# A change to a kernel

A Trainium2 kernel in raw Bass. Each change is traced through the code before it is run; then its result is given, and at the end why.

## The inputs

From the reference program:

~~~python
D_MODEL = 1024
BATCH = 1
SEQ = 512
DEPTH = 2
CHUNK = 64
HEAD_DIM = 64
GROUP_WIDTH = D_MODEL // 4
N_HEADS = GROUP_WIDTH // HEAD_DIM
ROPE_THETA = 10000.0
NEG_INF = -1e30
A_PREV_CHUNKS = 8
REL_CLIP = 128
MLA_NOPE_DIM = HEAD_DIM
MLA_ROPE_DIM = HEAD_DIM // 2
MLA_V_DIM = HEAD_DIM
MLA_Q_RANK = 192
MLA_KV_RANK = 128
Q_BLOCK = 128
SWA_WINDOW = 128
SWA_PREV_CHUNKS = SWA_WINDOW // CHUNK
SWA_KV_HEADS = 2
MEM_LEN = 256
MEM_HEADS = 4
SPLIT_WIDTHS = (
    GROUP_WIDTH, GROUP_WIDTH, GROUP_WIDTH, GROUP_WIDTH,
    MLA_Q_RANK, MLA_KV_RANK, MLA_ROPE_DIM, GROUP_WIDTH,
    GROUP_WIDTH, SWA_KV_HEADS * HEAD_DIM, SWA_KV_HEADS * HEAD_DIM, GROUP_WIDTH,
    GROUP_WIDTH, GROUP_WIDTH,
)
PROJ_WIDTH = sum(SPLIT_WIDTHS)
MIX_WIDTH = D_MODEL
FOURIER_WIDTH = MIX_WIDTH // 2
N_HEADS_2 = (MIX_WIDTH - FOURIER_WIDTH) // HEAD_DIM
N_KV_HEADS = 2
KV_GROUP = N_HEADS_2 // N_KV_HEADS
WINDOW = 128
BLOCK = 128
D_FF = 2816
CONV_WIDTH = 3
EPS = 1e-6
def setup_inputs(seed=0):
    out = dict(first_inputs(seed))
    for name, value in second_inputs(seed + 1).items():
        if name != "x":
            out[name + "_2"] = value
    return out
def setup_inputs(seed=0):
    import zlib
    import numpy as np
    out = dict(_drawn_inputs(seed))
    spreads = {}
    factors = {'rel_bias': 5.623,
     'mla_q_norm': 8.0,
     'w_uq': 2.736,
     'mla_kv_norm': 8.0,
     'swa_sinks': 8.0,
     'norm1_2': 3.302,
     'b_fourier_2': 3.193,
     'q_norm_2': 7.105,
     'k_norm_2': 7.786,
     'sink_2': 8.0,
     'g_fourier_out_2': 6.106,
     'g_attn_out_2': 5.27,
     'norm2_2': 5.481,
     'conv_b_2': 5.363}
    for name, (base, spread) in spreads.items():
        noise = np.random.default_rng([zlib.crc32(name.encode()), seed]).standard_normal(out[name].shape)
        drawn = base * np.exp(spread * noise) if base else spread * noise
        out[name] = __import__('jax').numpy.asarray(drawn.astype(out[name].dtype))
    for name, factor in factors.items():
        out[name] = (out[name] * factor).astype(out[name].dtype)
    return out
~~~

## The kernel

This version passes the check below. Parts that the changes do not touch are left out, as marked.

~~~python
from contextlib import ExitStack
import numpy as np
import concourse.bass as bass
from concourse import mybir
ALU = mybir.AluOpType
ACT = mybir.ActivationFunctionType
AX = mybir.AxisListType
F32 = mybir.dt.float32
F32R = mybir.dt.float32r
I32 = mybir.dt.int32
P = 128
DEPTH = 2
TOK = 512
DM = 1024
KD = DM // P
TT = TOK // P
# ... lines 17 to 23 stand in the diff
PITCH = SLOT + 48
LINES = 256
W_PHASE = 192
FOLDED = 256
SIN_COLS, EDGE_ROW = 2 * SEQF, 2 * SEQF + 2 * FOLDED
FOLD_COLS = 2 * TOK
UP_WIDTH = 2 * KD * P
HALF_SLOT = KD * P
ALPHA = (2.0 * DEPTH) ** 0.25
NEG = -1e30
RING = 4
# ... lines 35 to 41 stand in the diff
    return 2 * k if l == 0 and k < 2 else l * B1_CHUNKS + 2 + k
def b2_chunk(l, k):
    return B2_FIRST + l * B2_CHUNKS + k
def segments():
# ... lines 46 to 48 left out
    segs = [(c, end - c, SLOT, "mixed", c, by_act, pieces) for (c, by_act, pieces), (end, _, _) in zip(marks, marks[1:])]
    for l in range(DEPTH):
        if l:
            row = b2_chunk(0, 12) + 12 * (l - 1)
            segs.append((b2_chunk(l, 0), 2, SLOT, "mixed", row, True, 1))
            segs.append((b2_chunk(l, 2), 5, SLOT, "mixed", row + 2, True, PIECES))
# ... lines 55 to 68 stand in the diff
CHUNK_CQ, CHUNK_CV, CHUNK_U, CHUNK_CG, CHUNK_BG = 8, 9, 10, 11, 12
OUT_ORDER = [0, 1, 6, 7, 4, 5, 2, 3]
# ... lines 71 to 98 left out
def ring_plan():
    plan, uses, at, places = {}, [0] * 8, [0], [0]
    def take(*names, banks=range(RING)):
        for name in names:
            b = banks[at[0] % len(banks)]
            take_on(b, name)
            at[0] += 1
    def take_on(b, name):
        plan[name] = (places[0], b, uses[b])
        places[0] += 1
        uses[b] += 1
# ... lines 110 to 112 left out
        n, left = 0, list(units)
# ... lines 114 to 142 left out
    for l in range(DEPTH):
# ... lines 144 to 151 left out
        for b, name in ((2 + l, ("hms", l)), (0, ("u", l, 0, 0)), (3 - l, ("tv2", l)), (5, ("hmt", l)), (1, ("u", l, 1, 0)), (4, ("k_bc", l))):
            take_on(b, name)
        interleave(pairs_block2(l), fourier_units(l), 2)
        for b, name in ((2, ("yf_bc", l)), (3, ("ya_ms", l)), (4, ("ya_bc", l))):
# ... lines 156 to 168 stand in the diff
    def add(name, n):
        nonlocal at
        cols[name] = (at, n)
# ... lines 172 to 183 left out
def keys_of(branch, qt):
# ... lines 185 to 187 left out
    last = min(TT - 1, qt + 1) if branch == "W" else qt
# ... lines 189 to 191 left out
    for pair, heads, tile in groups:
# ... lines 193 to 217 left out
def build(nc, dram, out):
# ... lines 219 to 221 left out
    with ctx:
        base = -(-nc.sbuf_base // 64) * 64
        at = [base]
        def place(name, shape, dt, offset=None, phase=None):
            size = int(np.prod(shape[1:])) * 4
            if phase is not None:
                at[0] += (phase - at[0]) % LINES
            where = at[0] if offset is None else offset
            if offset is None:
                at[0] += -(-size // 32) * 32
            return nc.alloc_sbuf_tensor_at(name, shape, dt, offset=where)
        w_hi = place("w_hi", [P, 2, PITCH], F32R, phase=W_PHASE)
        pad = at[0] - 4 * (PITCH + PITCH - SLOT)
        w_stage = place("w_stage", [P, 2, SLOT], F32, at[0] - 4 * (PITCH - SLOT))
        at[0] += 4 * (2 * SLOT - (PITCH - SLOT))
        w_lo = place("w_lo", [P, 2, PITCH], F32R, phase=W_PHASE)
        at[0] -= 4 * (PITCH - SLOT)
        xt = place("xt", [P, KD, TOK], F32)
# ... lines 240 to 257 stand in the diff
        row_sum = place("row_sum", [P, 2, 8], F32, pad + 64)
        row_inv = place("row_inv", [P, 2, 8], F32, pad + 128)
# ... lines 260 to 265 left out
        union = at[0]
# ... lines 267 to 286 left out
        mix_l = place("mix_l", [P, KD, TOK], F32R, union + 16384)
        u_h, u_l = place1("u_h", [P, TT, TOK], F32R), place1("u_l", [P, TT, TOK], F32R)
        a_h, a_l = place1("a_h", [P, 4, SEQF], F32R), place1("a_l", [P, 4, SEQF], F32R)
# ... lines 290 to 303 stand in the diff
            return (probs[:, 0, :], probs[:, 1, :], probs[:, 2, :], w_fold[:, 0:TOK], w_fold[:, TOK:2 * TOK])[t]
        def V(name, k=0, n=1, rows=slice(0, P)):
            c0 = vec_cols[name][0] + k
            return vec[rows, c0:c0 + n]
        banks = [ctx.enter_context(nc.psum_tensor(f"ring{i}", [P, 512], F32)) for i in range(RING)]
        s_bank = [ctx.enter_context(nc.psum_tensor(f"scores{i}", [P, 512], F32)) for i in range(2)]
        o_bank = [ctx.enter_context(nc.psum_tensor(f"outs{i}", [P, 512], F32)) for i in range(2)]
        banks += s_bank + o_bank
        sems = {}
        def S(name):
            if name not in sems:
                sems[name] = ctx.enter_context(nc.semaphore(name))
            return sems[name]
        class Chain:
            def __init__(self, eng, name):
                self.eng, self.sem, self.n, self.i, self.per = eng, S(name), 0, None, 0
            def step(self, ins):
                self.n += 1
                ins.then_inc(self.sem, 1)
                self.eng.wait_ge(self.sem, self.n if self.i is None else self.i * self.per + self.n)
            def enter(self, i, per):
                self.i, self.per, self.first = i, per, self.n
            def leave(self, times):
                assert self.n - self.first == self.per, (self.n - self.first, self.per)
                self.n = self.first + self.per * times
                self.i = None
        def bank(name):
            return banks[ring[name][1]]
        def wait_full(eng, name, i=None, per=0):
            v = ring[name][0] + 1
            eng.wait_ge(S("ring_full"), v if i is None else i * per + v)
        def freed(name):
            return S(f"ring_freed{ring[name][1]}")
        def wait_taken(eng, name, i=None, per=0):
            v = ring[name][2] + 1
            eng.wait_ge(freed(name), v if i is None else i * per + v)
# ... lines 340 to 385 left out
        def _(sp):
# ... lines 387 to 390 left out
            def swaps_behind(c):
                for l in range(DEPTH):
# ... lines 393 to 411 left out
                    if c == b2_chunk(l, 4):
                        for t in (2, 3):
                            wait_taken(sp, ("q", l, t))
                        swap_halves(g[:, 2:4, :], q2[:, 2:4, :], slice(0, P), 32, "q_swapped1")
                        wait_taken(sp, ("k", l))
                        swap_halves(g[:, 4, :], k2[:, :], slice(0, P), 32, "k_swapped")
# ... lines 418 to 424 stand in the diff
                    load_constants()
                if kind == "mixed":
                    swaps_behind(chunk(0))
            def load_constants():
                sp.dma_start(vec[:, :], dram["vec"]).then_inc(S("vec_loaded"), 16)
# ... lines 430 to 432 left out
                sp.dma_start(masks[:, :, :], dram["masks"]).then_inc(S("const_loaded"), 16)
                sp.dma_start(convw[:, :, :, :], dram["convw"]).then_inc(S("const_loaded"), 16)
                sp.dma_start(bias_r[:, :, :], bass.AP(dram["relb"].tensor, 1, [[1, P], [BIAS_ROW, 4], [1, TOK]])).then_inc(S("bias_loaded"), 16)
            stream_loop(sp, load, written_out=True)
# ... lines 437 to 443 stand in the diff
                        pool.wait_ge(S("w_used"), chunk(-1))
                    for n in range(pieces):
                        cols = slice(n * width // pieces, (n + 1) * width // pieces)
                        ins = nc.gpsimd.tensor_tensor(w_hi[:, slot, cols], w_stage[:, slot, cols],
# ... lines 448 to 452 left out
                if by_act == "fold":
                    source, width = w_fold, 2 * FOLD_COLS
                    pool.wait_ge(S(f"w_landed{slot}"), use(0) * 16 + 16)
                    for n in range(pieces):
                        first = n % (pieces // 2) * 2 * FOLD_COLS // pieces
                        cols = slice(first, first + 2 * FOLD_COLS // pieces)
                        mirrored = slice(FOLD_COLS + first, FOLD_COLS + first + 2 * FOLD_COLS // pieces)
                        ins = nc.gpsimd.tensor_tensor(w_fold[:, mirrored if 2 * n >= pieces else cols], w_stage[:, slot, cols],
# ... lines 461 to 467 left out
                for n in range(pieces):
                    cols = slice(n * width // pieces, (n + 1) * width // pieces)
                    ins = nc.gpsimd.tensor_tensor(w_lo[:, slot, cols], source[:, cols], w_hi[:, slot, cols].bitcast(F32), ALU.subtract)
# ... lines 471 to 475 left out
        def _(pe):
            used = [False]
            def begin_chunk(c, by_halves=False):
                if by_halves:
                    pe.wait_ge(S("half_split"), c)
                else:
                    pe.wait_ge(S("w_split"), c + 1)
                used[0] = not isinstance(c, int) or c >= 1
            def mm(o, lhs, rhs, start, stop, last=False):
                ins = nc.tensor.matmul(o, lhs, rhs, start=start, stop=stop, skip_group_check=True)
                if last:
                    ins.then_inc(S("ring_full"), 1)
                elif used[0]:
                    ins.then_inc(S("w_used"), 1)
                    used[0] = False
                return ins
# ... lines 492 to 502 left out
            def proj(name, slot, t, i=None, per=0, ready=None, halves=False, midway=None, other_half=None):
                o = acquire(name, i, per)
                for k in range(KD):
                    if halves and k == 0:
                        pe.wait_ge(S("first_split"), 1)
                    if halves and k == KD // 2:
                        pe.wait_ge(S("w_split"), 1)
                    if other_half is not None and k == KD // 2:
                        pe.wait_ge(S("w_split"), other_half + 1)
                    if midway is not None and k == KD // 2:
                        midway()
                    if ready is not None:
                        pe.wait_ge(S("x_split"), ready + k + 1)
                    r3(o[:, :], wtile(w_hi, slot, k, t), wtile(w_lo, slot, k, t), xh[:, k, :], xl[:, k, :],
                       k == 0, k == KD - 1, k == KD - 1)
# ... lines 518 to 823 left out
            for l in range(DEPTH):
# ... lines 825 to 888 left out
                for n in range(KD // 2):
# ... lines 890 to 892 left out
                    for k, t in [(k, t) for k in range(KD) for t in range(2)] if n == 0 else [(k, t) for t in range(2) for k in range(KD)]:
                        if n == 0 and t == 0:
                            pe.wait_ge(S("mix_split"), KD * (DEPTH + l) + k + 1)
                        r3(o[t][:, :], wtile(w_hi, c % 2, k, t), wtile(w_lo, c % 2, k, t), mix_h[:, k, :], mix_l[:, k, :],
                           k == 0, k == KD - 1, k == KD - 1)
# ... lines 898 to 922 stand in the diff
                        for s in range(4):
                            begin_chunk(i * 4 + (c + s))
                            o = acquire(("down", l, h, s), i, 1)
# ... lines 926 to 933 left out
        def _(act):
            A = nc.scalar.activation
            chain = Chain(act, "act_chain")
            def load(dst, src, name):
                act.dma_start(dst, src).then_inc(S(name), 16)
# ... lines 939 to 942 left out
            def round_chunk(c, width=SLOT, half=None, folded=None):
                first, last = (0, width) if half is None else (half * width // 2, (half + 1) * width // 2)
                source = w_stage[:, c % 2, :] if folded is None else w_fold
                if half != 1:
                    if folded is None:
                        act.wait_ge(S(f"w_landed{c % 2}"), c // 2 * 16 + 16)
                    else:
                        act.wait_ge(S("w_folded"), folded + 1)
                    if c >= 2:
                        act.wait_ge(S("w_used"), c - 1)
                ins = A(w_hi[:, c % 2, first:last], source[:, first:last], ACT.Copy)
                if half != 0:
                    ins.then_inc(S("w_hi_done"), 1)
# ... lines 956 to 1010 left out
            def evac(name, dst, func=ACT.Copy, rows=slice(0, P), cols=slice(0, TOK), **kw):
                wait_full(act, name)
                A(dst, bank(name)[rows, cols], func, **kw).then_inc(freed(name), 1)
# ... lines 1014 to 1162 left out
            for l in range(DEPTH):
# ... lines 1164 to 1244 left out
                for k in range(KD):
                    act.wait_ge(S("mix_normed"), KD * l + k + 1)
                    A(mix_h[:, k, :], g[:, k, :], ACT.Copy).then_inc(S("mix_hi"), 1)
                    if k == 1:
                        wait_full(act, ("ya_ms", l))
                        A(stat[:, 4:8], bank(("ya_ms", l))[:, 0:4], ACT.Sqrt, bias=V("eps6"), scale=2.0).then_inc(freed(("ya_ms", l)), 1)
                    if k in (1, 2):
                        round_chunk(b2_chunk(l, 9), half=k - 1)
                def prepare_norm(names, gain, gl, k):
# ... lines 1254 to 1301 stand in the diff
                    if l + 1 < DEPTH:
# ... lines 1303 to 1308 stand in the diff
                        wait_taken(act, ("down", l, 1, k))
                        act.dma_start(out[k], xt[:, k, :]).then_inc(S("stored"), 16)
            act.wait_ge(S("stored"), 16 * KD)
        @block.vector
        def _(dve):
            v = nc.vector
            chain = Chain(dve, "dve_chain")
            step = chain.step
# ... lines 1317 to 1438 left out
                v.tensor_tensor(g[:, 0, :], g[:, 0, :], g[:, k, :], ALU.add).then_inc(S("sq_sum"), 1)
            x_stage = [1]
            def x_lo(k, gain=None):
                dve.wait_ge(S("x_hi"), KD * x_stage[0] + k + 1)
                if gain is None:
                    ins = v.tensor_tensor(xl[:, k, :], xt[:, k, :], xh[:, k, :].bitcast(F32), ALU.subtract)
                else:
                    ins = v.scalar_tensor_tensor(out=xl[:, k, :], in0=xt[:, k, :], scalar=V(gain, k), in1=xh[:, k, :].bitcast(F32),
                                                 op0=ALU.mult, op1=ALU.subtract)
                ins.then_inc(S("x_split"), 1)
                if k == KD - 1:
                    x_stage[0] += 1
# ... lines 1451 to 1559 left out
            for l in range(DEPTH):
                def norm_inv(n):
# ... lines 1562 to 1572 left out
                def branch_norm(k):
                    bc = ("yf_bc" if k < 4 else "ya_bc", l)
                    wait_full(dve, bc)
                    v.scalar_tensor_tensor(out=g[:, k, :], in0=g[:, k, :], scalar=V(("gf" if k < 4 else "ga", l), k % 4), in1=bank(bc)[:, :],
                                           op0=ALU.mult, op1=ALU.mult).then_inc(S("mix_normed"), 1)
                def mix_lo(k):
# ... lines 1579 to 1585 stand in the diff
                    v.scalar_tensor_tensor(out=q2[:, t, :] if t < 4 else k2[:, :], in0=bank(name)[:, :], scalar=V(("qn" if t < 4 else "kn", l)),
                                           in1=tmp[:, 0, :], op0=ALU.mult, op1=ALU.mult).then_inc(freed(name), 1)
# ... lines 1588 to 1619 left out
                def u_fold(n):
                    name, t = ("u", l, n % TT, n // TT), n % TT
                    dve.wait_ge(S("u_side"), 2 * TT * l + n + 1)
                    for part, op in ((1, ALU.add), (2, ALU.subtract)):
                        ins = v.scalar_tensor_tensor(out=eo[:, n % 2, part, :], in0=bank(name)[:, 0:P], scalar=rtok[:, t:t + 1],
# ... lines 1625 to 1698 left out
                dve.sem_inc(freed(("ya_bc", l)), 1)
                mix_lo(KD - 1)
# ... lines 1701 to 1748 stand in the diff
                            square_sum(2 * l + 2, k - 1)
                        if h == 1 and l + 1 < DEPTH and k >= 1:
                            x_lo(k - 1, ("g1", l + 1))
# ... lines 1752 to 1759 left out
def head_cols(heads, first=0):
# ... lines 1761 to 1763 left out
def layouts(i):
# ... lines 1765 to 1772 left out
        cols = {}
        for name, first in (("aq", 0), ("ak", 256), ("av", 512), ("ag", 768), ("bg", 1376), ("mq", 2400), ("mg", 2656)):
            for t in range(2):
                cols[f"{name}{t}"] = w[:, first + t * P:first + t * P + P]
        for name, first in (("cq", 1632), ("cg", 2144)):
# ... lines 1778 to 1815 left out
    for l in range(DEPTH):
# ... lines 1817 to 1826 left out
        wo = x["w_o_2"][l][np.concatenate([np.arange(512), head_cols(w_order, 512)])]
        for k in range(4):
# ... lines 1829 to 1837 stand in the diff
    f["pos"] = x["positions"]
# ... lines 1839 to 1852 left out
    f["cos_w"] = np.tile(np.cos(ang.astype(np.float64)).astype(np.float32), (4, 1))
    f["sin_w"] = np.tile(np.sin(ang.astype(np.float64)).astype(np.float32), (4, 1)) * half_sign(32)
    cols, n = vector_columns()
# ... lines 1856 to 1877 left out
        put(("g2", l), by_tile(x["norm2_2"][l]))
    f["vec"] = vec
    taps = np.concatenate([x["conv_w_2"], x["conv_b_2"][:, None]], 1)
# ... lines 1881 to 1887 left out
    dram = {k: nc.dram_tensor(f"in_{k}", a.shape, mybir.dt.from_np(a.dtype), kind="ExternalInput").ap() for k, a in arrays.items()}
# ... lines 1889 to 1893 left out
~~~

## The check

Each version is built for the chip and then run in the instruction-level simulator with its race detector on. The run must end, and the outputs must be finite and agree with the reference within bounds. A version can fail by a data race, a semaphore race, a deadlock, NaN or inf, wrong values, a read of memory that it has not written, or a refusal by the build. The simulator fills memory that was never written with NaN and refuses most reads of bytes that still belong to an earlier tile.

## Change 1, to the kernel above

~~~diff
--- before.py
+++ after.py
@@ -17,7 +17,11 @@
 HD = 64
 MEM = 256
 FT = 22
-HALVES = ((0, 12), (12, 10))
+PASSES = ((0, 11), (11, 11))
+PAIRED = ((2, 10), (12, 22))
+SEVENS = [f for first, last in PAIRED for f in range(first, last, 2)]
+HALF_TOK = TOK // 2
+QUARTER = KD // 2 * P
 BIAS_ROW = 640
 SEQF = 258
 SLOT = 2 * 2 * 516
@@ -35,7 +39,7 @@
 PIECES = 8
 SCALE_B = float((HD + HD // 2) ** -0.5)
 B1_CHUNKS = 19
-B2_FIRST, B2_CHUNKS = DEPTH * B1_CHUNKS, 12 + 12 + 8 + 10 + 8
+B2_FIRST, B2_CHUNKS = DEPTH * B1_CHUNKS, 12 + FT + KD * len(PASSES)
 def mem_chunk(l, half):
     return 2 * half + 1 if l == 0 else l * B1_CHUNKS + half
 def b1_chunk(l, k):
@@ -55,14 +59,18 @@
             segs.append((b2_chunk(l, 7), 1, SLOT, "mixed", row + 7, "fold", PIECES))
             segs.append((b2_chunk(l, 8), 4, SLOT, "mixed", row + 8, True, PIECES))
         c = b2_chunk(l, 12)
-        for n, (f0, nf) in enumerate(HALVES):
-            early = 2 if n == 0 else 0
-            if early:
-                segs.append((c, early, UP_WIDTH, "up", l * FT, True, PIECES))
-            segs.append((c + early, nf - early, UP_WIDTH, "up", l * FT + f0 + early, True, 1))
+        for n, (f0, nf) in enumerate(PASSES):
+            first, last = PAIRED[n]
+            early = first - f0
+            segs.append((c, early, UP_WIDTH, "up", l * FT + f0, True, PIECES if n == 0 else 1))
+            segs.append((c + early, last - first, UP_WIDTH, f"pair{l}", l * FT + first, True, seven(l, first) - (c + early) // 2))
+            if last < f0 + nf:
+                segs.append((c + last - f0, f0 + nf - last, UP_WIDTH, "up", l * FT + last, True, 1))
             segs.append((c + nf, KD, nf * P, f"down{n}", l * KD, True, 1))
             c += nf + KD
     return segs
+def seven(l, f):
+    return l * len(SEVENS) + SEVENS.index(f)
 W_IN_TILES = ["aq0", "aq1", "ak0", "ak1", "av0", "av1", "ag0", "ag1", "mq0", "mq1", "mg0", "mg1",
               "bkv", "bq0", "bq1", "ck", "cq0", "cq1", "cv", None, None, None, "cg0", "cg1", "bg0", "bg1"]
 AHEAD = 12
@@ -156,13 +164,19 @@
             take_on(b, name)
         for t in range(KD):
             take_on((0, 1, 3, 2)[t % 4], ("wo", l, t))
-        for h, (f0, nf) in enumerate(HALVES):
+        for h, (f0, nf) in enumerate(PASSES):
             for f in range(f0, f0 + nf):
-                take(("gate", l, f))
-                take(("val", l, f))
+                side = 2 * (f in (0, 10) or f in SEVENS)
+                for b, kind in ((side, "gate"), (side + 1, "val")):
+                    if f in SEVENS:
+                        plan[(kind, l, f)] = (None, b, uses[b])
+                        uses[b] += 1
+                    else:
+                        take_on(b, (kind, l, f))
                 if f == 0:
                     take_on(4, ("ms", 2 * l + 1))
-            take(*[("down", l, h, t) for t in range(KD)])
+            for t in range(KD):
+                take_on(((0, 1, 2, 3), (2, 3, 0, 1))[h][t % 4], ("down", l, h, t))
     return plan
 def vector_columns():
     cols, at = {}, 0
@@ -240,18 +254,23 @@
         xh = place("xh", [P, KD, TOK], F32R, phase=0)
         xl = place("xl", [P, KD, TOK], F32R)
         g = place("g", [P, KD, TOK], F32)
+        feed_forward = at[0]
         probs = place("probs", [P, 3, TOK], F32)
         probs_t = place("probs_t", [P, 2, TOK], F32)
         tmp = place("tmp", [P, 4, TOK], F32)
         pos_i = place("pos_i", [P, TOK], I32, at[0] - 4 * TOK * 4)
-        ident = place("ident", [P, P], F32)
-        ones = place("ones", [P, 1], F32)
-        masks = place("masks", [P, 8, P], F32)
         bias_r = place("bias_r", [P, 4, TOK], F32)
         cos64 = place("cos64", [P, TOK], F32)
         sin64 = place("sin64", [P, TOK], F32)
         cos32 = place("cos32", [P, TOK], F32)
         sin32 = place("sin32", [P, TOK], F32)
+        t_hi = place("t_hi", [P, KD // 2, 4, HALF_TOK], F32R, feed_forward)
+        t_lo = place("t_lo", [P, KD // 2, 4, HALF_TOK], F32R, feed_forward + 8 * KD // 2 * TOK)
+        t_aside = place("t_aside", [P, KD // 2, 4, HALF_TOK], F32, feed_forward + 8 * KD // 2 * TOK)
+        rstd = place("rstd", [P, TOK], F32, feed_forward + 16 * KD // 2 * TOK)
+        ident = place("ident", [P, P], F32)
+        ones = place("ones", [P, 1], F32)
+        masks = place("masks", [P, 8, P], F32)
         vec = place("vec", [P, n_vec], F32)
         convw = place("convw", [P, DEPTH, FT, 8], F32)
         neg_max = place("neg_max", [P, 2, 8], F32, pad)
@@ -290,14 +309,19 @@
         pq_h = place("pq_h", [P, 5, SEQF], F32R, union)
         pq_l = place("pq_l", [P, 5, SEQF], F32R, union + 5 * SEQF * 4 + 24)
         y_sq = place("y_sq", [P, 4, TOK], F32, union + 4 * TT * TOK * 2)
-        act_h = place("act_h", [P, 12, TOK], F32R, union)
-        act_l = place("act_l", [P, 12, TOK], F32R, union + 12 * TOK * 4)
+        act_h = place("act_h", [P, 11, TOK], F32R, union)
+        act_l = place("act_l", [P, 11, TOK], F32R, union + 11 * TOK * 4)
+        at_s = union + 22 * TOK * 4 + 64
+        sum_h = place("sum_h", [P, 3, QUARTER], F32R, at_s)
+        sum_l = place("sum_l", [P, 2, QUARTER], F32R, at_s + 12 * QUARTER)
+        sums = place("sums", [P, 3, QUARTER], F32, feed_forward - 16 * TOK)
+        last_l = place("last_l", [P, QUARTER], F32R, feed_forward - 4 * TOK)
         q2, k2, v2 = place1("q2", [P, 4, TOK]), place1("k2", [P, TOK]), place1("v2", [P, TT, P])
         eo = place1("eo", [P, 2, 3, P])
         w_fold = place1("w_fold", [P, 2 * FOLD_COLS])
         head_inv = place1("head_inv", [P, 5, TT, 2])
         yp = place1("yp", [P, 2, SEQF])
-        head_ones = place("head_ones", [P, 40], F32, union + 25 * TOK * 4)
+        head_ones = place("head_ones", [P, 40], F32, at_s + 20 * QUARTER)
         y_squares = [y_sq[:, k, :] for k in range(4)]
         ya_squares = [tmp[:, 1, :], tmp[:, 2, :], tmp[:, 3, :], probs[:, 0, :]]
         def head_sq(t):
@@ -418,7 +442,7 @@
             def load(slot, chunk, row, use, width, kind, reuse, by_act, pieces):
                 if reuse:
                     sp.wait_ge(S("w_split"), chunk(-1))
-                sp.dma_start(w_stage[:, slot, 0:width], dram[kind][row]).then_inc(S(f"w_landed{slot}"), 16)
+                sp.dma_start(w_stage[:, slot, 0:width], dram["up" if kind.startswith("pair") else kind][row]).then_inc(S(f"w_landed{slot}"), 16)
                 if not reuse and slot == 0:
                     sp.dma_start(mem_f[:, :, :], dram["mem"]).then_inc(S("mem_loaded"), 16)
                 elif not reuse:
@@ -437,7 +461,30 @@
         @block.gpsimd
         def _(pool):
             pool.wait_ge(S("one_row_set"), 1)
+            def split_seven(slot, chunk, use, shift, l):
+                def part(q):
+                    return w_stage[:, slot, q * QUARTER:(q + 1) * QUARTER]
+                pool.wait_ge(S(f"w_landed{slot}"), use(0) * 16 + 16)
+                pool.wait_ge(S("w_split"), chunk(-1))
+                pool.wait_ge(S("sq_sum"), (KD - 1) * (2 * l + 2))
+                nc.gpsimd.tensor_tensor(sums[:, 1, :], part(0), part(3), ALU.add).then_inc(S("summed"), 1)
+                pool.wait_ge(S("summed"), use(shift) * 4 + 1)
+                nc.gpsimd.tensor_tensor(part(3), part(3), part(2), ALU.add).then_inc(S("summed"), 1)
+                pool.wait_ge(S("summed"), use(shift) * 4 + 2)
+                nc.gpsimd.tensor_tensor(sums[:, 0, :], part(3), part(0), ALU.add).then_inc(S("summed"), 1)
+                pool.wait_ge(S("summed"), use(shift) * 4 + 3)
+                nc.gpsimd.tensor_tensor(sums[:, 2, :], sums[:, 0, :], part(1), ALU.add).then_inc(S("summed"), 1)
+                pool.wait_ge(S("s_hi"), use(shift + 1))
+                nc.gpsimd.tensor_tensor(w_lo[:, slot, 0:UP_WIDTH], w_stage[:, slot, 0:UP_WIDTH], w_hi[:, slot, 0:UP_WIDTH].bitcast(F32),
+                                        ALU.subtract).then_inc(S("s_half"), 1)
+                pool.wait_ge(S("w_hi_done"), chunk(1))
+                nc.gpsimd.tensor_tensor(sum_l[:, :, :], sums[:, 0:2, :], sum_h[:, 0:2, :].bitcast(F32), ALU.subtract)
+                nc.gpsimd.tensor_tensor(last_l[:, :], sums[:, 2, :], sum_h[:, 2, :].bitcast(F32), ALU.subtract).then_inc(S("w_split"), 1)
             def split(slot, chunk, row, use, width, kind, reuse, by_act, pieces):
+                if kind.startswith("pair"):
+                    if slot == 0:
+                        return split_seven(slot, chunk, use, pieces, int(kind[4:]))
+                    pieces = 1
                 if not by_act:
                     pool.wait_ge(S(f"w_landed{slot}"), use(0) * 16 + 16)
                     if reuse:
@@ -898,25 +945,58 @@
                         if n == 0 and k == 1 and t == 1:
                             pe.wait_ge(S("ya_inv"), l + 1)
                             spread(("ya_bc", l), rtok, 4)
+                def seven_products(f, i, c):
+                    n = seven(l, f)
+                    pe.wait_ge(S("s_half"), i + (n + 1))
+                    pe.wait_ge(S("normed"), i * 4 + 2 * (FT * l + f - 1))
+                    used[0] = True
+                    def product(out, wh, wl, xs):
+                        for j in range(KD // 2):
+                            w, (x_h, x_l) = slice(j * P, j * P + P), xs(j)
+                            mm(out, wl[:, w], x_h, j == 0, False)
+                            mm(out, wh[:, w], x_l, False, False)
+                            ins = mm(out, wh[:, w], x_h, False, j == KD // 2 - 1)
+                        ins.then_inc(S("s_done"), 1)
+                    def x_block(odd, half):
+                        cols = slice(half * HALF_TOK, (half + 1) * HALF_TOK)
+                        return lambda j: (xh[:, 2 * j + odd, cols], xl[:, 2 * j + odd, cols])
+                    def t_block(b):
+                        return lambda j: (t_hi[:, j, b, :], t_lo[:, j, b, :])
+                    def quarter(q):
+                        return w_hi[:, 0, q * QUARTER:(q + 1) * QUARTER], w_lo[:, 0, q * QUARTER:(q + 1) * QUARTER]
+                    left, right = slice(0, HALF_TOK), slice(HALF_TOK, TOK)
+                    product(s_bank[0][:, left], *quarter(0), x_block(0, 0))
+                    product(s_bank[1][:, left], *quarter(1), x_block(1, 0))
+                    product(o_bank[1][:, left], *quarter(2), t_block(2))
+                    product(s_bank[0][:, right], *quarter(3), t_block(0))
+                    pe.wait_ge(S("w_split"), i * 2 + (c + 1))
+                    product(o_bank[0][:, right], sum_h[:, 0, :], sum_l[:, 0, :], t_block(3))
+                    product(s_bank[1][:, right], sum_h[:, 2, :], last_l[:, :], x_block(1, 1))
+                    product(o_bank[0][:, left], sum_h[:, 1, :], sum_l[:, 1, :], t_block(1))
+                def plain(f, c, i=0):
+                    begin_chunk(i * 2 + c)
+                    if f > 1:
+                        pe.wait_ge(S("act_split"), i * 2 + (FT * l + f - 1))
+                    proj(("gate", l, f), c % 2, 0, i, 1)
+                    proj(("val", l, f), c % 2, 1, i, 1)
                 c = c0 + 12
-                for h, (f0, nf) in enumerate(HALVES):
-                    first = 0
+                for h, (f0, nf) in enumerate(PASSES):
+                    first, last = PAIRED[h]
                     if h == 0:
-                        first = 2
                         begin_chunk(c)
                         proj(("gate", l, 0), c % 2, 0, ready=KD * (DEPTH + 2 * l + 1))
                         proj(("val", l, 0), c % 2, 1)
                         pe.wait_ge(S("sq_sum"), (KD - 1) * (2 * l + 2))
                         mean_everywhere(("ms", 2 * l + 1), [g[:, 0, :]])
-                        begin_chunk(c + 1)
-                        proj(("gate", l, 1), (c + 1) % 2, 0)
-                        proj(("val", l, 1), (c + 1) % 2, 1)
-                    with pe.Fori(0, (nf - first) // 2) as i:
-                        for s in range(2):
-                            f = f0 + first + s
-                            begin_chunk(i * 2 + (c + first + s))
-                            proj(("gate", l, f), (c + first + s) % 2, 0, i, 1)
-                            proj(("val", l, f), (c + first + s) % 2, 1, i, 1)
+                        plain(1, c + 1)
+                        pe.wait_ge(S("t_split"), 2 * KD // 2 * (l + 1))
+                    else:
+                        plain(f0, c)
+                    with pe.Fori(0, (last - first) // 2) as i:
+                        seven_products(first, i, c + first - f0)
+                        plain(first + 1, c + first - f0 + 1, i)
+                    if last < f0 + nf:
+                        plain(last, c + last - f0)
                     c += nf
                     pe.wait_ge(S("act_split"), FT * l + f0 + nf - 2)
                     with pe.Fori(0, 2) as i:
@@ -1254,48 +1334,99 @@
                     wait_taken(act, names(k))
                     A(g[:, k, :], xt[:, k, :], ACT.Square).then_inc(S("norm_sq"), 1)
                     A(xh[:, k, :], xt[:, k, :], ACT.Copy, scale=V((gain, gl), k)).then_inc(S("x_hi"), 1)
+                def y_rows(j):
+                    pair = KD // 2 * l + j
+                    act.wait_ge(S("out_taken"), 8 * DEPTH + 4 * (l + 1))
+                    if pair:
+                        act.wait_ge(S("t_split"), 2 * pair)
+                    for odd in range(2):
+                        k = 2 * j + odd
+                        A(t_aside[:, j, odd, :], xt[:, k, HALF_TOK:TOK], ACT.Copy, scale=V(("g2", l), k)).then_inc(S("y_done"), 1)
+                        A(o_bank[odd][:, :], xt[:, k, :], ACT.Copy, scale=V(("g2", l), k)).then_inc(S("y_done"), 1)
+                def t_high(j):
+                    pair = KD // 2 * l + j
+                    act.wait_ge(S("t_summed"), 4 * pair + 1)
+                    A(t_aside[:, j, 2, :], o_bank[0][:, 0:HALF_TOK], ACT.Copy).then_inc(S("t_copied"), 1)
+                    for odd in range(2):
+                        if odd:
+                            act.wait_ge(S("t_summed"), 4 * pair + 4)
+                        A(t_hi[:, j, 2 * odd:2 * odd + 2, :], o_bank[odd][:, :].rearrange("p (b c) -> p b c", b=2), ACT.Copy).then_inc(S("t_hi"), 1)
                 for k in range(KD):
                     prepare_norm(lambda k: ("wo", l, k), "g2", l, k)
                     if k in (1, 3, 5):
                         round_chunk(b2_chunk(l, 10 + k // 2), SLOT if k < 5 else UP_WIDTH)
+                    if k in (5, 7):
+                        t_high((k - 5) // 2)
+                    if k in (3, 5, 7):
+                        y_rows((k - 3) // 2)
                 round_chunk(b2_chunk(l, 13), UP_WIDTH)
-                evac(("ms", 2 * l + 1), tmp[:, 0, :], ACT.Sqrt, bias=V("eps6"))
-                round_chunk(b2_chunk(l, 14), UP_WIDTH)
+                t_high(2)
+                y_rows(3)
+                t_high(3)
+                evac(("ms", 2 * l + 1), rstd[:, :], ACT.Sqrt, bias=V("eps6"))
                 def round_weights(i, c, width):
                     act.wait_ge(S(f"w_landed{c % 2}"), i * 16 + (c // 2 * 16 + 16))
                     act.wait_ge(S("w_used"), i * 2 + (c - 1))
                     A(w_hi[:, c % 2, 0:width], w_stage[:, c % 2, 0:width], ACT.Copy).then_inc(S("w_hi_done"), 1)
+                def round_seven(i, c, n, part):
+                    if part == 0:
+                        act.wait_ge(S("summed"), i * 4 + (4 * n + 2))
+                        act.wait_ge(S("w_used"), i * 2 + (c - 1))
+                        A(w_hi[:, 0, 0:UP_WIDTH], w_stage[:, 0, 0:UP_WIDTH], ACT.Copy).then_inc(S("s_hi"), 1)
+                    else:
+                        act.wait_ge(S("summed"), i * 4 + (4 * n + 4))
+                        A(sum_h[:, :, :], sums[:, :, :], ACT.Copy).then_inc(S("w_hi_done"), 1)
                 c0 = b2_chunk(l, 12)
-                for h, (f0, nf) in enumerate(HALVES):
-                    def glu(i, first, width):
-                        for s in range(2):
-                            f = FT * l + f0 + first + s
-                            taps = i * 2 + (f0 + first + s)
-                            for v, kind in enumerate(("gate", "val")):
-                                act.wait_ge(S("normed"), i * 4 + (2 * f + v + 1))
-                                A(g[:, 4 * s + 2 + v, :], bank((kind, l, f0 + first + s))[:, :], ACT.Identity, bias=convw[:, l, taps, 4 * v + 3:4 * v + 4],
-                                  scale=convw[:, l, taps, 4 * v + 1:4 * v + 2]).then_inc(S("tap_done"), 1)
-                            if first > 0 or s > 0 or h > 0:
-                                round_weights(i, c0 + first + s + 2, width)
-                            wait_taken(act, ("gate", l, f0 + first + s), i, 1)
-                            A(o_bank[s][:, :], g[:, 4 * s + 2, :], ACT.Silu).then_inc(S("silu_done"), 1)
-                            act.wait_ge(S("prod_done"), i * 2 + (f + 1))
-                            A(act_h[:, i * 2 + (first + s), :], o_bank[s][:, :], ACT.Copy).then_inc(S("act_hi"), 1)
-                    first = 0
+                round_seven(0, c0 + 2, seven(l, 2), 0)
+                round_seven(0, c0 + 2, seven(l, 2), 1)
+                for h, (f0, nf) in enumerate(PASSES):
+                    def glu(i, f, between=None):
+                        for v, kind in enumerate(("gate", "val")):
+                            act.wait_ge(S("normed"), i * 4 + (2 * (FT * l + f) + v + 1))
+                            A(g[:, 2 + v, :], bank((kind, l, f))[:, :], ACT.Identity, bias=convw[:, l, i * 2 + f, 4 * v + 3:4 * v + 4],
+                              scale=convw[:, l, i * 2 + f, 4 * v + 1:4 * v + 2]).then_inc(S("tap_done"), 1)
+                        if between:
+                            between()
+                        wait_taken(act, ("gate", l, f), i, 1)
+                        product = bank(("gate", l, f))[:, :]
+                        A(product, g[:, 2, :], ACT.Silu).then_inc(S("silu_done"), 1)
+                        act.wait_ge(S("prod_done"), i * 2 + (FT * l + f + 1))
+                        A(act_h[:, i * 2 + (f - f0), :], product, ACT.Copy).then_inc(S("act_hi"), 1)
+                    def seven_copies(i, f):
+                        n = seven(l, f)
+                        act.wait_ge(S("s_done"), i * 7 + (7 * n + 4))
+                        A(g[:, 0, :], s_bank[0][:, :], ACT.Copy).then_inc(S("s_copied"), 1)
+                        A(g[:, 1, HALF_TOK:TOK], o_bank[1][:, 0:HALF_TOK], ACT.Copy).then_inc(S("s_copied"), 1)
+                    def two_chunks(i, f):
+                        n = seven(l, f)
+                        seven_copies(i, f)
+                        if f + 2 in SEVENS:
+                            round_seven(i, c0 + f - f0 + 2, n + 1, 0)
+                            glu(i, f, lambda: round_seven(i, c0 + f - f0 + 2, n + 1, 1))
+                            round_weights(i, c0 + f - f0 + 3, UP_WIDTH)
+                            glu(i, f + 1)
+                        else:
+                            up = f + 2 < f0 + nf
+                            glu(i, f, lambda: round_weights(i, c0 + f - f0 + 2, UP_WIDTH if up else nf * P))
+                            glu(i, f + 1, lambda: round_weights(i, c0 + f - f0 + 3, nf * P))
+                    first, last = PAIRED[h]
                     if h == 0:
-                        glu(0, 0, UP_WIDTH)
-                        first = 2
-                    with act.Fori(0, (nf - first) // 2 - 1) as i:
-                        glu(i, first, UP_WIDTH)
-                    glu(0, nf - 2, nf * P)
+                        glu(0, 0)
+                    glu(0, first - 1, lambda: round_weights(0, c0 + first - f0 + 1, UP_WIDTH))
+                    with act.Fori(0, (last - first) // 2 - 1) as i:
+                        two_chunks(i, first)
+                    two_chunks(0, last - 2)
+                    if last < f0 + nf:
+                        glu(0, last, lambda: round_weights(0, c0 + last - f0 + 2, nf * P))
                     c0 += nf
                     if h == 0:
                         with act.Fori(0, 3) as i:
                             for s in range(2):
                                 round_weights(i, c0 + 2 + s, nf * P)
                         c0 += KD
-                        for s in range(2):
-                            round_weights(0, c0 + s, UP_WIDTH)
+                        round_weights(0, c0, UP_WIDTH)
+                        for part in range(2):
+                            round_seven(0, c0 + 1, seven(l, f0 + nf + 1), part)
                 for k in range(KD):
                     if k + 2 < KD:
                         round_weights(0, c0 + 2 + k, nf * P)
@@ -1303,6 +1434,9 @@
                         if k + 2 == KD:
                             round_chunk(b2_chunk(l + 1, 0))
                         prepare_norm(lambda k: ("down", l, 1, k), "g1", l + 1, k)
+                        if k == 0:
+                            load(cos64[:, :], dram["cos_w"], "tables_loaded")
+                            load(sin64[:, :], dram["sin_w"], "tables_loaded")
                         if k + 1 == KD:
                             round_chunk(b2_chunk(l + 1, 1))
                     else:
@@ -1579,7 +1713,7 @@
                     dve.wait_ge(S("mix_hi"), KD * (DEPTH + l) + k + 1)
                     v.tensor_tensor(mix_l[:, k, :], g[:, k, :], mix_h[:, k, :].bitcast(F32), ALU.subtract).then_inc(S("mix_split"), 1)
                 norm_inv(2 * l)
-                dve.wait_ge(S("tables_loaded"), 48)
+                dve.wait_ge(S("tables_loaded"), 48 + 32 * l)
                 def scaled(t):
                     name = ("q", l, t) if t < 4 else ("k", l)
                     dve.wait_ge(S("head_sq"), 5 * l + t + 1)
@@ -1701,48 +1835,97 @@
                 def add_residual(name, k):
                     wait_full(dve, name)
                     v.tensor_tensor(xt[:, k, :], xt[:, k, :], bank(name)[:, :], ALU.add).then_inc(freed(name), 1)
+                def t_sums(j):
+                    pair = KD // 2 * l + j
+                    y12_y22, t1, x_even, x_odd = t_aside[:, j, 0:2, :], t_aside[:, j, 2, :], o_bank[0], o_bank[1]
+                    left, right = slice(0, HALF_TOK), slice(HALF_TOK, TOK)
+                    dve.wait_ge(S("y_done"), 4 * pair + 3)
+                    v.tensor_tensor(x_even[:, :].rearrange("p (b c) -> p b c", b=2), x_even[:, :].rearrange("p (b c) -> p b c", b=2), y12_y22,
+                                    ALU.subtract).then_inc(S("t_summed"), 1)
+                    dve.wait_ge(S("y_done"), 4 * pair + 4)
+                    v.tensor_tensor(x_odd[:, left], x_odd[:, left], t_aside[:, j, 1, :], ALU.subtract).then_inc(S("t_summed"), 1)
+                    dve.wait_ge(S("t_copied"), pair + 1)
+                    v.tensor_tensor(x_odd[:, right], x_odd[:, right], t1, ALU.add).then_inc(S("t_summed"), 1)
+                    dve.wait_ge(S("t_summed"), 4 * pair + 2)
+                    v.tensor_tensor(x_odd[:, left], x_odd[:, left], t1, ALU.subtract).then_inc(S("t_summed"), 1)
+                def t_low(j):
+                    dve.wait_ge(S("t_summed"), 4 * (KD // 2 * l + j) + 4)
+                    for odd in range(2):
+                        dve.wait_ge(S("t_hi"), 2 * (KD // 2 * l + j) + odd + 1)
+                        v.tensor_tensor(t_lo[:, j, 2 * odd:2 * odd + 2, :], o_bank[odd][:, :].rearrange("p (b c) -> p b c", b=2),
+                                        t_hi[:, j, 2 * odd:2 * odd + 2, :].bitcast(F32), ALU.subtract).then_inc(S("t_split"), 1)
                 for k in range(KD):
                     add_residual(("wo", l, k), k)
                     if k >= 2:
                         square_sum(2 * l + 1, k - 1)
                     if k >= 1:
                         x_lo(k - 1, ("g2", l))
+                    if k in (5, 7):
+                        t_low((k - 5) // 2)
+                    if k in (3, 5, 7):
+                        t_sums((k - 3) // 2)
+                x_lo(KD - 1, ("g2", l))
                 square_sum(2 * l + 1, KD - 1)
-                x_lo(KD - 1, ("g2", l))
+                t_low(2)
+                t_sums(3)
+                t_low(3)
                 wait_taken(dve, ("ms", 2 * l + 1))
-                v.reciprocal(tmp[:, 0, :], tmp[:, 0, :]).then_inc(S("norm_inv"), 1)
+                v.reciprocal(rstd[:, :], rstd[:, :]).then_inc(S("norm_inv"), 1)
                 dve.wait_ge(S("norm_inv"), 2 * l + 2)
-                for h, (f0, nf) in enumerate(HALVES):
-                    def glu(i, first):
-                        for s in range(2):
-                            f = FT * l + f0 + first + s
-                            for kind, c in (("gate", 0), ("val", 1)):
-                                name = (kind, l, f0 + first + s)
-                                wait_full(dve, name, i, 4)
-                                v.tensor_tensor(bank(name)[:, :], bank(name)[:, :], tmp[:, 0, :], ALU.mult).then_inc(S("normed"), 1)
-                            for kind, c in (("gate", 0), ("val", 1)):
-                                name = (kind, l, f0 + first + s)
-                                hh, cc = bank(name)[:, :], g[:, 4 * s + 2 + c, :]
-                                dve.wait_ge(S("tap_done"), i * 4 + (2 * f + c + 1))
-                                step(v.scalar_tensor_tensor(out=cc[:, 1:TOK], in0=hh[:, 0:TOK - 1], scalar=convw[:, l, i * 2 + (f0 + first + s), 4 * c:4 * c + 1],
-                                                            in1=cc[:, 1:TOK], op0=ALU.mult, op1=ALU.add))
-                                v.scalar_tensor_tensor(out=cc[:, 0:TOK - 1], in0=hh[:, 1:TOK], scalar=convw[:, l, i * 2 + (f0 + first + s), 4 * c + 2:4 * c + 3],
-                                                       in1=cc[:, 0:TOK - 1], op0=ALU.mult, op1=ALU.add).then_inc(freed(name), 1)
-                            wait_taken(dve, ("val", l, f0 + first + s), i, 1)
-                            dve.wait_ge(S("silu_done"), i * 2 + (f + 1))
-                            v.tensor_tensor(o_bank[s][:, :], o_bank[s][:, :], g[:, 4 * s + 3, :], ALU.mult).then_inc(S("prod_done"), 1)
-                            dve.wait_ge(S("act_hi"), i * 2 + (f + 1))
-                            v.tensor_tensor(act_l[:, i * 2 + (first + s), :], o_bank[s][:, :], act_h[:, i * 2 + (first + s), :].bitcast(F32),
-                                            ALU.subtract).then_inc(S("act_split"), 1)
-                            dve.wait_ge(S("act_split"), i * 2 + (f + 1))
-                    first = 0
-                    if h == 0:
-                        glu(0, 0)
-                        first = 2
-                    with dve.Fori(0, (nf - first) // 2) as i:
+                for h, (f0, nf) in enumerate(PASSES):
+                    def glu(i, f):
+                        for c, kind in enumerate(("gate", "val")):
+                            hh, cc = bank((kind, l, f))[:, :], g[:, 2 + c, :]
+                            dve.wait_ge(S("tap_done"), i * 4 + (2 * (FT * l + f) + c + 1))
+                            step(v.scalar_tensor_tensor(out=cc[:, 1:TOK], in0=hh[:, 0:TOK - 1], scalar=convw[:, l, i * 2 + f, 4 * c:4 * c + 1],
+                                                        in1=cc[:, 1:TOK], op0=ALU.mult, op1=ALU.add))
+                            v.scalar_tensor_tensor(out=cc[:, 0:TOK - 1], in0=hh[:, 1:TOK], scalar=convw[:, l, i * 2 + f, 4 * c + 2:4 * c + 3],
+                                                   in1=cc[:, 0:TOK - 1], op0=ALU.mult, op1=ALU.add).then_inc(freed((kind, l, f)), 1)
+                        wait_taken(dve, ("val", l, f), i, 1)
+                        product = bank(("gate", l, f))[:, :]
+                        dve.wait_ge(S("silu_done"), i * 2 + (FT * l + f + 1))
+                        v.tensor_tensor(product, product, g[:, 3, :], ALU.mult).then_inc(S("prod_done"), 1)
+                        dve.wait_ge(S("act_hi"), i * 2 + (FT * l + f + 1))
+                        v.tensor_tensor(act_l[:, i * 2 + (f - f0), :], product, act_h[:, i * 2 + (f - f0), :].bitcast(F32),
+                                        ALU.subtract).then_inc(S("act_split"), 1)
+                        dve.wait_ge(S("act_split"), i * 2 + (FT * l + f + 1))
+                    def plain(i, f):
+                        for kind in ("gate", "val"):
+                            name = (kind, l, f)
+                            wait_full(dve, name, i, 2)
+                            v.tensor_tensor(bank(name)[:, :], bank(name)[:, :], rstd[:, :], ALU.mult).then_inc(S("normed"), 1)
+                        glu(i, f)
+                    def combine(i, f):
+                        n = seven(l, f)
+                        left, right = slice(0, HALF_TOK), slice(HALF_TOK, TOK)
+                        p1, n5, t, n4 = g[:, 0, left], g[:, 0, right], g[:, 1, left], g[:, 1, right]
+                        gate, val = [bank((kind, l, f)) for kind in ("gate", "val")]
+                        dve.wait_ge(S("s_copied"), i * 2 + (2 * n + 2))
+                        dve.wait_ge(S("s_done"), i * 7 + (7 * n + 7))
+                        v.tensor_tensor(t, o_bank[0][:, right], p1, ALU.subtract).then_inc(S("s_comb"), 1)
+                        v.tensor_tensor(gate[:, :], s_bank[1][:, :], g[:, 0, :], ALU.add).then_inc(S("s_comb"), 1)
+                        dve.wait_ge(S("s_comb"), i * 6 + (6 * n + 2))
+                        v.tensor_tensor(gate[:, right], gate[:, right], t, ALU.subtract).then_inc(S("s_comb"), 1)
+                        v.tensor_tensor(val[:, left], o_bank[0][:, left], t, ALU.add).then_inc(S("s_comb"), 1)
+                        dve.wait_ge(S("s_comb"), i * 6 + (6 * n + 4))
+                        v.tensor_tensor(gate[:, :], gate[:, :], rstd[:, :], ALU.mult).then_inc(S("normed"), 1)
+                        v.tensor_tensor(val[:, right], val[:, left], n5, ALU.subtract).then_inc(S("s_comb"), 1)
+                        dve.wait_ge(S("s_comb"), i * 6 + (6 * n + 5))
+                        v.tensor_tensor(val[:, left], val[:, left], n4, ALU.add).then_inc(S("s_comb"), 1)
+                        dve.wait_ge(S("s_comb"), i * 6 + (6 * n + 6))
+                        v.tensor_tensor(val[:, :], val[:, :], rstd[:, :], ALU.mult).then_inc(S("normed"), 1)
+                        dve.wait_ge(S("normed"), i * 4 + (2 * (FT * l + f) + 2))
+                    first, last = PAIRED[h]
+                    for f in range(f0, first):
+                        plain(0, f)
+                    with dve.Fori(0, (last - first) // 2) as i:
                         chain.enter(i, 4)
+                        combine(i, first)
                         glu(i, first)
-                        chain.leave((nf - first) // 2)
+                        plain(i, first + 1)
+                        chain.leave((last - first) // 2)
+                    for f in range(last, f0 + nf):
+                        plain(0, f)
                     for k in range(KD):
                         add_residual(("down", l, h, k), k)
                         if h == 1 and l + 1 < DEPTH and k >= 2:
@@ -1829,9 +2012,13 @@
             mixed.append(padded(tiles_of(wo[:, k * 256:k * 256 + 256])))
     f["mixed"] = np.stack(mixed)
     up = x["w_up_2"].reshape(DEPTH, KD, P, 2, FT, P)
-    f["up"] = np.ascontiguousarray(up.transpose(0, 4, 2, 1, 3, 5)).reshape(DEPTH * FT, P, KD * 256)
+    up = np.ascontiguousarray(up.transpose(0, 4, 2, 1, 3, 5))
+    quarters = np.concatenate([up[:, :, :, 0::2, 0], up[:, :, :, 1::2, 0], up[:, :, :, 1::2, 1], up[:, :, :, 0::2, 1]], 3)
+    up, quarters = up.reshape(DEPTH, FT, P, KD * 256), quarters.reshape(DEPTH, FT, P, KD * 256)
+    up[:, SEVENS] = quarters[:, SEVENS]
+    f["up"] = up.reshape(DEPTH * FT, P, KD * 256)
     down = x["w_down_2"].reshape(DEPTH, FT, P, KD, P)
-    for n, (f0, nf) in enumerate(HALVES):
+    for n, (f0, nf) in enumerate(PASSES):
         f[f"down{n}"] = np.ascontiguousarray(down[:, f0:f0 + nf].transpose(0, 3, 2, 1, 4)).reshape(DEPTH * KD, P, nf * P)
     f["x"] = tiles_of(x["x"][0].T)
     f["mem"] = tiles_of(x["mem"][0].T)
~~~

### Trace

1. Hunks in order.
   - Constants: HALVES becomes PASSES (0,11),(11,11), with PAIRED (2,10),(12,22), SEVENS, HALF_TOK=256, QUARTER=512. B2_CHUNKS becomes 12+22+16=50.
   - segments(): new "pair{l}" segments and `seven()`.
   - ring_plan: gate/val get fixed banks, sevens get no place number, and down tiles get fixed banks.
   - SBUF: ident, ones and masks move. t_hi, t_lo, t_aside and rstd overlay probs through sin32. act_h/act_l shrink to 11 rows; sum_h, sum_l, sums, last_l are new; head_ones moves.
   - SP: a "pair" kind reads dram["up"].
   - Pool: `split_seven`, with semaphores summed, s_hi, s_half.
   - PE: `seven_products` and `plain`, with s_done.
   - ACT: `y_rows` and `t_high` in the wo loop (y_done, t_copied, t_hi), round_seven, a new glu, and reloads of cos64/sin64.
   - DVE: wait on tables_loaded 48+32*l, `t_sums` and `t_low` (t_summed, t_split), combine, a new glu.
   - Host: quarter ordering of w_up, and down{n} by PASSES.

2. Chunk counts. The old constant was 12+12+8+10+8=50 and the new one is 12+22+8*2=50. Pass 0: two "up", eight "pair0", one "up" (f=10), eight down, giving 11+8. Pass 1: one "up" (f=11), ten "pair", eight down. The total is 38, plus 12 makes 50. For f=2 the chunk is b2_chunk(l,14), even, hence slot 0; for f=12 it is c0+12+19+1=c0+32, also even. This closes.

3. SBUF overlay. From feed_forward the layout is probs 0–6144, probs_t to 10240, tmp to 18432, bias_r to 26624, cos64 to 28672, sin64 to 30720, cos32 to 32768, sin32 to 34816. t_hi takes 4*4*256*4=16384 bytes at 0, t_lo and t_aside take 16384–32768, and rstd takes 32768–34816. The overlay ends exactly where ident now begins, so the moved constants are not touched. Layer 1 needs cos64/sin64 again. They are loaded after `wait_taken(act, names(0))` for ("down",0,1,0), and the PE issued that product after every product that reads t_lo. MATMULs complete in program order, as the Trainium skill's TensorE page states. DVE waits for 80. Any readers of the other overlaid tables in block 2 would be in omitted lines.

4. Union space. act_h plus act_l take 22*2048=45056 bytes. at_s is 64 later, sum_h takes 6144, sum_l takes 4096, and head_ones starts at union+55360 against union+51200 before. `head_ones` starts 4160 bytes later, and the total cannot be formed from printed lines.

5. Legality of the first new operations. `t_sums` op 1 is `v.tensor_tensor(x_even..., x_even..., y12_y22, ALU.subtract)`: one PSUM input, one SBUF input, fp32 output to PSUM. `t_low` and `combine` also take one PSUM input each. ACT writes fp32 into o_bank. The Pool operations touch SBUF only. All legal.

6. Banks in the wo phase. wo uses banks 0–3 and ms uses bank 4, while y_rows uses o_bank, banks 6 and 7. ACT waits `out_taken` at 20 for l=0 before writing them. Its increments are in omitted lines.

7. y_rows(0) against t_sums(0), l=0, pair=0. ACT produces y_done 1 (t_aside even), 2 (o_bank[0]), 3 (t_aside odd), 4 (o_bank[1]). DVE op 1 waits 3, which covers both t_aside rows and o_bank[0]. Op 2 waits 4. Both waits can be met at k=3: ACT's y_rows(0) follows prepare_norm(3), which needs ("wo",0,3) taken, and DVE did that at the head of its own k=3.

8. Op 3 of t_sums(0): does its wait get met? The line is `dve.wait_ge(S("t_copied"), pair + 1)`, that is t_copied ≥ 1. The only increment of t_copied is in t_high: `A(t_aside[:, j, 2, :], o_bank[0][:, 0:HALF_TOK], ACT.Copy).then_inc(S("t_copied"), 1)`. The position of t_high(0) on ACT is `if k in (5, 7): t_high((k - 5) // 2)`, so it runs at k=5, after prepare_norm(4) and prepare_norm(5).

9. What prepare_norm(4) needs. Its first line is `wait_taken(act, names(k))` with ("wo",l,4). The plan puts wo t on (0,1,3,2)[t%4], so wo 0 and wo 4 both use bank 0. wo 4's use number is one above wo 0's, so the wait needs one more increment of ring_freed0 than wo 0 supplied. That increment comes only from `add_residual(("wo", l, 4), 4)`, which carries `.then_inc(freed(name), 1)` on DVE at k=4.

10. DVE order by hand.
    - k=0..2: residuals, square_sum, x_lo.
    - k=3: add_residual(3), square_sum(1,2), x_lo(2), t_sums(0): op 1, op 2, then the wait for t_copied ≥ 1.
    - k=4: add_residual(4), only after that wait passes.

    ACT order: k=3 prepare_norm(3), round_chunk, y_rows(0); k=4 prepare_norm(4), waiting for add_residual(4). ACT stops at k=4 and DVE stops inside k=3.

11. Could another route break the cycle? The printed body of prepare_norm starts with wait_taken and has no call of t_high, and t_copied appears in no old semaphore use. Could bank 0 be freed by another user? The next users of bank 0 are gate f=0 (side 2*1=2, hence banks 2 and 3) and gate f=1 (bank 0). The PE reaches f=1 only after the mean of g, which waits sq_sum 7*(2l+2) and therefore later DVE work. No other free arrives. The waits sit in each engine's own in-order instruction stream, so DVE cannot move add_residual(4) ahead of its wait. The cycle is DVE → t_copied → ACT k=5 → ACT k=4 → ring_freed0 → DVE k=4.

12. Does the pair index change this? For l=1, pair=4 and the wait is 5 against four earlier copies, so the shape is the same. The tail calls are different: ACT runs t_high(2), y_rows(3), t_high(3) after its loop, but t_sums(2) at DVE k=7 is preceded by add_residual(7), so that tail would have closed. Only t_sums(0) and t_sums(1) come two residual tiles before their copy.

13. Remaining places, briefly. chain.enter(i, 4): glu steps twice, plain's glu twice, combine never, giving 4, so the assertion holds. combine increments s_comb six times (t, gate, gate right, val left, val right, val left) with waits at 2, 4, 5 and 6, consistent. Seven products give seven s_done. seven_copies waits for 4, after products 0, 1, 2 and 3 have written s_bank[0] in both halves and o_bank[1] left. split_seven reaches `summed` 4 per use. None of these runs before the cycle in step 11.

14. Weighing. The space total and the omitted out_taken lines are small unknowns. The circular wait in block 2, layer 0, holds on every schedule and comes before any feed-forward code. The forecast is a hang at k=3/k=4 of the wo loop.

Verdict before the run: it deadlocks (chance of passing: 3 in 100).

### Result

The version deadlocked.

~~~text
DeadlockException: Deadlock detected!
simulate(): machine quiescent with 24 timeline(s) still parked — deadlock:
  core 0 I-12144: parked on SemWait { wait: SyncWait { sync_type: semaphore, id: 190, ant_name: Some("t_copied"), wait_mode: sem_ge_imm, wait_value: Some(1), wait_reg: None }, receive_overhead_ns: 7 }
  core 0 I-13636: parked on SemWait { wait: SyncWait { sync_type: semaphore, id: 107, ant_name: Some("w_split"), wait_mode: sem_ge_reg, wait_value: None, wait_reg: Some("SP_tmp_312") }, receive_overhead_ns: 0 }
  core 0 I-5393: parked on SemWait { wait: SyncWait { sync_type: semaphore, id: 107, ant_name: Some("w_split"), wait_mode: sem_ge_imm, wait_value: Some(51), wait_reg: None }, receive_overhead_ns: 12 }
  core 0 I-818: parked on SemWait { wait: SyncWait { sync_type: semaphore, id: 124, ant_name: Some("w_hi_done"), wait_mode: sem_ge_imm, wait_value: Some(51), wait_reg: None }, receive_overhead_ns: 35 }
[cut]
~~~

## Trying a fix

Steps 8 to 11 found it: the parked `t_copied` wait for 1 is `t_sums(0)`. The copy belongs straight after `y_rows`. Separately, `down` 0 takes the `Silu` bank of `f0 + nf - 2`, which `act_split` at `FT * l + f0 + nf - 2` leaves uncounted; likely a hidden race.

~~~diff
--- before.py
+++ after.py
@@ -999,5 +999,5 @@
                         plain(last, c + last - f0)
                     c += nf
-                    pe.wait_ge(S("act_split"), FT * l + f0 + nf - 2)
+                    pe.wait_ge(S("act_split"), FT * l + f0 + nf - 1)
                     with pe.Fori(0, 2) as i:
                         for s in range(4):
@@ -1344,8 +1344,8 @@
                         A(t_aside[:, j, odd, :], xt[:, k, HALF_TOK:TOK], ACT.Copy, scale=V(("g2", l), k)).then_inc(S("y_done"), 1)
                         A(o_bank[odd][:, :], xt[:, k, :], ACT.Copy, scale=V(("g2", l), k)).then_inc(S("y_done"), 1)
+                    act.wait_ge(S("t_summed"), 4 * pair + 1)
+                    A(t_aside[:, j, 2, :], o_bank[0][:, 0:HALF_TOK], ACT.Copy).then_inc(S("t_copied"), 1)
                 def t_high(j):
                     pair = KD // 2 * l + j
-                    act.wait_ge(S("t_summed"), 4 * pair + 1)
-                    A(t_aside[:, j, 2, :], o_bank[0][:, 0:HALF_TOK], ACT.Copy).then_inc(S("t_copied"), 1)
                     for odd in range(2):
                         if odd:
~~~

ACT now copies t1 after the first subtraction of `t_sums(j)`, which needs only `y_done` from the same `y_rows(j)`; DVE then goes on to its next residual. The raised `act_split` wait needs only f = 9 or 20, whose ACT and DVE work awaits no `down` product. Space and counts stay. The feed-forward code, reached for the first time, and omitted lines around the overlay are the remaining risk. Chance of passing: 73 in 100.

The patched version passed the check.

The run confirms that the moved copy cures the hang; the patched version was not run on a chip. The `act_split` hunk, never run alone, is a guess at left-out lines and not proven. The forecast's "needs only `y_done`" holds for that subtraction's own wait but not for its place in DVE's stream: `t_sums(1)` also stands behind `t_low(0)`, whose `t_hi` waits are met because ACT runs `t_high(0)` before `y_rows(1)`.

## Why change 1 failed

The deciding rule comes from the code: an engine's waits stand in its own stream, and this cycle has no other increment. Before the change, the loop's printed DVE wait on ACT was in `x_lo(k - 1)`, for a tile whose residual DVE had already added. A chip would hang too (not run); the Trainium skill's page on debugging hangs lists an unsatisfiable set of semaphore waits as a cause.

The trace in hindsight. The forecast was right, and steps 8 to 10 decided it. Step 11 has a false phrase, "The next users of bank 0 are gate f=0": `side` is 2 for f=0, so that gate is on bank 2, as its own bracket says; gate f=1 is the next user, and the cycle stands. The result settles step 6's doubt: the left-out `out_taken` increments were not what stopped the run. It also shows that the build placed the memory whose total step 4 left open. In the patched version the run went on through the feed-forward code and passed, so in the simulator the table readers of step 3 and the counts of step 13 gave no fault.

To carry over. When a helper split between two engines is interleaved into a loop in which the engines already wait on each other, compare the iteration where each wait stands with the iteration where the other engine makes its increment, and list what that engine must pass first.
